# A change to a kernel

A Trainium2 kernel in raw Bass. Each change is traced through the code before it is run; then its result is given, and at the end why.

## The inputs

From the reference program:

~~~python
D_MODEL = 2048
BATCH = 1
SEQ = 256
DEPTH = 2
N_MIXERS = 2
N_MLA = (DEPTH + N_MIXERS - 1) // N_MIXERS
N_HGRN = DEPTH // N_MIXERS
RMS_EPS = 1e-6
MLA_HEADS = 16
Q_LORA = 512
KV_LORA = 512
QK_NOPE = 128
QK_ROPE = 64
QK_HEAD = QK_NOPE + QK_ROPE
V_HEAD = 128
MLA_A_DIM = Q_LORA + KV_LORA + QK_ROPE
ROPE_THETA = 10000.0
Q_BLOCK = 128
HGRN_HEADS = 16
HGRN_EXPAND = 128
HGRN_HEAD_V = D_MODEL // HGRN_HEADS
HGRN_FDIM = HGRN_HEADS * HGRN_EXPAND
HGRN_VDIM = HGRN_HEADS * HGRN_HEAD_V
HGRN_IN_DIM = 2 * HGRN_FDIM + 2 * HGRN_VDIM
CHUNK = 64
D_FF = 5632
CONV_W = 3
PLE_DIM = 256
kernel_name = 'hybrid_mla_hgrn2_convffn_ple'
_drawn_inputs = setup_inputs
def setup_inputs(seed: int = 0) -> dict:
    key = jax.random.key(seed)
    ks = jax.random.split(key, 26)
    x = jax.random.normal(ks[0], (BATCH, SEQ, D_MODEL), jnp.float32)
    p = jax.random.normal(ks[1], (DEPTH, BATCH, SEQ, PLE_DIM), jnp.float32)
    positions = (jnp.arange(SEQ, dtype=jnp.int32)[None, :] + jax.random.randint(ks[2], (BATCH, 1), 0, 4096, dtype=jnp.int32)).astype(jnp.int32)
    return {
        'x': x,
        'p': p,
        'positions': positions,
        'mix_norm': _gain(ks[3], (DEPTH, D_MODEL)),
        'ffn_norm': _gain(ks[4], (DEPTH, D_MODEL)),
        'ple_norm': _gain(ks[5], (DEPTH, D_MODEL)),
        'mla_w_a': _w(ks[6], (N_MLA, D_MODEL, MLA_A_DIM), D_MODEL),
        'mla_q_norm': _gain(ks[7], (N_MLA, Q_LORA)),
        'mla_w_uq': _w(ks[8], (N_MLA, Q_LORA, MLA_HEADS * QK_HEAD), Q_LORA),
        'mla_kv_norm': _gain(ks[9], (N_MLA, KV_LORA)),
        'mla_w_ukv': _w(ks[10], (N_MLA, KV_LORA, MLA_HEADS * (QK_NOPE + V_HEAD)), KV_LORA),
        'mla_qk_gain_q': _gain(ks[11], (N_MLA, QK_HEAD)),
        'mla_qk_gain_k': _gain(ks[12], (N_MLA, QK_HEAD)),
        'mla_w_o': _w(ks[13], (N_MLA, MLA_HEADS * V_HEAD, D_MODEL), MLA_HEADS * V_HEAD),
        'hgrn_lb_logits': 0.5 * jax.random.normal(ks[14], (DEPTH, HGRN_FDIM), jnp.float32),
        'hgrn_w_in': _w(ks[15], (N_HGRN, D_MODEL, HGRN_IN_DIM), D_MODEL),
        'hgrn_o_norm': _gain(ks[16], (N_HGRN, HGRN_VDIM)),
        'hgrn_w_o': _w(ks[17], (N_HGRN, HGRN_VDIM, D_MODEL), HGRN_VDIM),
        'ffn_w_in': _w(ks[18], (DEPTH, D_MODEL, 2 * D_FF), D_MODEL),
        'ffn_conv_w': _w(ks[19], (DEPTH, CONV_W, D_FF), CONV_W),
        'ffn_conv_b': 0.01 * jax.random.normal(ks[20], (DEPTH, D_FF), jnp.float32),
        'ffn_w_down': _w(ks[21], (DEPTH, D_FF, D_MODEL), D_FF),
        'ple_w_proj': _w(ks[22], (DEPTH, PLE_DIM, D_MODEL), PLE_DIM),
        'ple_w_gate': _w(ks[23], (DEPTH, D_MODEL, D_MODEL), D_MODEL),
    }
def setup_inputs(seed=0):
    import zlib
    import numpy as np
    out = dict(_drawn_inputs(seed))
    spreads = {}
    factors = {'mix_norm': 3.883,
     'ffn_norm': 3.09,
     'ple_norm': 8.0,
     'mla_q_norm': 8.0,
     'mla_kv_norm': 8.0,
     'mla_qk_gain_q': 8.0,
     'mla_qk_gain_k': 8.0,
     'hgrn_o_norm': 6.796,
     'ffn_conv_b': 8.0}
    for name, (base, spread) in spreads.items():
        noise = np.random.default_rng([zlib.crc32(name.encode()), seed]).standard_normal(out[name].shape)
        drawn = base * np.exp(spread * noise) if base else spread * noise
        out[name] = jnp.asarray(drawn.astype(out[name].dtype))
    for name, factor in factors.items():
        out[name] = (out[name] * factor).astype(out[name].dtype)
    return out
~~~

## The kernel

This version passes the check below. Parts that the changes do not touch are left out, as marked.

~~~python
from contextlib import ExitStack
import numpy as np
import concourse.bass as bass
from concourse import mybir
F32 = mybir.dt.float32
F32R = mybir.dt.float32r
I32 = mybir.dt.int32
ALU = mybir.AluOpType
ACT = mybir.ActivationFunctionType
AX = mybir.AxisListType
P = 128
T = 256
D = 2048
KT = D // P
HEADS = 16
PAIRS = HEADS // 2
LORA_T = 4
ROPE = 64
QK = 192
FF = 5632
FFT = FF // P
CH = 4
NCH = FFT // CH
# ... lines 24 to 29 stand in the diff
U_Q, U_K, U_V = 6, 4, 4
U_O = 16
U_F = 3 * FFT
U_PP, U_PG = 2, 16
U_H = 4 * HEADS
BASE = {}
_n = 0
for _name, _c in (("a", U_A), ("q", U_Q), ("k", U_K), ("v", U_V), ("o0", U_O), ("f0", U_F), ("pp0", U_PP), ("pg0", U_PG),
                  ("h", U_H), ("o1", U_O), ("f1", U_F), ("pp1", U_PP), ("pg1", U_PG)):
    BASE[_name] = _n
    _n += _c
UNITS = _n
# ... lines 42 to 50 left out
for _name, _c in (("mix", 2 * KT), ("ffn", 2 * KT), ("ple", 2 * KT), ("cq", 4), ("ckv", 4), ("gq_nope", 1), ("gq_pe", 1),
# ... lines 52 to 57 left out
class Lin:
    def __init__(self, c, k=0, i=None):
        self.c, self.k, self.i = c, k, i
    def __add__(self, n):
        return Lin(self.c + n, self.k, self.i)
    def __sub__(self, n):
        return Lin(self.c - n, self.k, self.i)
    def __mul__(self, n):
        return Lin(self.c * n, self.k * n, self.i)
    def slot(self, m):
        assert self.k % m == 0
        return self.c % m
    def rounds(self, m):
        assert self.k % m == 0
        return Lin(self.c // m, self.k // m, self.i)
    @property
    def moving(self):
        return self.i is not None and self.k != 0
    @property
    def v(self):
        return self.i * self.k + self.c if self.moving else self.c
def count(n):
    return n.v if isinstance(n, Lin) and n.moving else max(n.c if isinstance(n, Lin) else n, 0)
AHEAD = 4
ROPE_STEPS = 27
def ahead(n):
    return count(n + AHEAD) if isinstance(n, Lin) and n.moving or count(n) else 0
# ... lines 85 to 100 left out
def build(nc, wstream, x_t, p_t, positions, table, mats, masks, out):
    with ExitStack() as ctx:
# ... lines 103 to 126 left out
        sm = sb("sm", [4, T])
# ... lines 128 to 130 left out
        lvlmask = sb("lvlmask", [LEVELS * P + T], I32)
# ... lines 132 to 136 left out
        xb = sb("xb", [KT, 2 * T], F32R, zb)
# ... lines 138 to 174 left out
        ssb = sm[:].rearrange("p (a b) t -> p a b t", a=2)
# ... lines 176 to 202 left out
        cl = sb("cl", [LEVELS + 1, T], F32, zh)
        am = sb("am", [3, P], F32, zh)
        osq = sb("osq", [T], F32, zh)
# ... lines 206 to 210 left out
        bank = [ctx.enter_context(nc.psum_tensor(f"bank{k}", [P, 512], F32)) for k in range(8)]
# ... lines 212 to 248 left out
        s.c_log = sem("c_log")
# ... lines 250 to 294 left out
        s.z_ready = sem("z_ready")
# ... lines 296 to 302 left out
        s.cl_ready = sem("cl_ready")
# ... lines 304 to 307 left out
        s.lvl_done = sem("lvl_done")
        s.am_step = sem("am_step")
        s.am_cleared = sem("am_cleared")
        s.ho_done = sem("ho_done")
        s.osq_done = sem("osq_done")
        s.o_summed = sem("o_summed")
        s.o_log = sem("o_log")
        s.o_rstd = sem("o_rstd")
        s.o_step = sem("o_step")
        ahead_act = [s.o_log, s.exp_done, s.qk_log, s.pt_copied, s.pg_ready, s.ex_done]
        ahead_dve = [s.masked, s.ox_ready, s.qk_scaled, s.q_roped, s.am_step, s.o_step]
        ahead_pool = [s.pm_ready, s.cl_ready, s.h_added]
        ahead_pe = [s.turned, s.o_done, s.ho_done, s.qk_summed, s.scored, s.lvl_done]
        block = ctx.enter_context(nc.Block())
        xin = x_t.rearrange("(k p) t -> p k t", p=P)
        pin = p_t.rearrange("l (k p) t -> l p k t", p=P)
        def pairs(t, m):
            return bass.AP(t, 0, [[2 * T, P], [2 * m, T // (2 * m)], [T + m, 2], [1, m]])
        def vraw(m):
            return (sm, dsum)[(m // 4) % 2][:, m % 4, :]
        def conv_col(layer, tap, f):
            return f + (COLS["conv_w"] + (layer * 3 + tap) * FFT)
        @block.sync
        def _(sp):
            sp.dma_start(tab[:], table).then_inc(s.tab_in, 16)
            sp.dma_start(posi[:], positions.partition_broadcast(P).rearrange("p a t -> p (a t)")).then_inc(s.pos_in, 16)
            sp.dma_start(h[:, 0:4, :], xin[:, 0:4, :]).then_inc(s.x_in[0], 16)
            sp.dma_start(raw[:, 0, :], wstream[0]).then_inc(s.raw_in[0], 16)
            for k in range(1, 4):
                sp.dma_start(h[:, 4 * k:4 * k + 4, :], xin[:, 4 * k:4 * k + 4, :]).then_inc(s.x_in[k], 16)
            for u in range(1, 4):
                sp.dma_start(raw[:, u, :], wstream[u]).then_inc(s.raw_in[u], 16)
                if u == 1:
                    sp.dma_start(mat[:], mats).then_inc(s.mat_in, 16)
            sp.dma_start(lvlmask[:], masks).then_inc(s.mask_in, 16)
            def load(u):
                sp.wait_ge(s.lo_done, count((u - 4) * 2 + 2))
                src = wstream[bass.ds(u.v, 1)].rearrange("a p n -> p (a n)") if u.moving else wstream[u.c]
                sp.dma_start(raw[:, u.slot(4), :], src).then_inc(s.raw_in[u.slot(4)], 16)
# ... lines 347 to 367 left out
        def _(act):
# ... lines 369 to 373 left out
            def split(u, halves=(0, 1)):
                act.wait_ge(s.raw_in[u.slot(4)], count(u.rounds(4) * 16 + 16))
                for k in halves:
                    act.wait_ge(s.quarter_done, count((u - 2) * 4 + 2 * k + 2))
                    act.activation(whi[:, u.slot(2), k * 1024:(k + 1) * 1024], raw[:, u.slot(4), k * 1024:(k + 1) * 1024],
                                   ACT.Copy).then_inc(s.hi_done, 1)
            def copy_p1(tile, quarter):
                act.wait_ge(s.quarter_done, count(quarter))
                act.wait_ge(s.evacuated, count(tile - 3))
                act.activation(p1[:, tile.slot(4), :], bank[tile.slot(4)][:, T:2 * T], ACT.Copy).then_inc(s.p1_copied, 1)
            def x_upper(gain, xbuf, kt):
                act.activation(row(xbuf, kt)[:, 0:T], row(h, kt), ACT.Copy, scale=col(tab, kt + gain)).then_inc(s.x_hi, 1)
            def x_square(nn, kt):
# ... lines 387 to 389 left out
                act.activation(sqb[:, n.slot(2), :], row(h, kt), ACT.Square).then_inc(s.sq_done, 1)
# ... lines 391 to 404 left out
            for k in range(4):
                act.wait_ge(s.x_in[k], 16)
                for kt in range(4 * k, 4 * k + 4):
                    x_upper(COLS["mix"], xa, Lin(kt))
                if k == 0:
                    split(Lin(0))
            split(Lin(1))
            for kt in range(4):
                x_square(0, Lin(kt))
            def store_v(g):
                act.wait_ge(s.v_turned, count(g + 1))
                for t in range(2):
                    act.activation(vt[:, t, 512 * g:512 * g + 512], bank[4 + t][:], ACT.Copy).then_inc(s.v_stored, 1)
            for j in range(U_A):
                split(Lin(j + 2), (0,))
                copy_p1(Lin(j), Lin(4 * j + 4))
# ... lines 421 to 439 stand in the diff
                    act.activation(rc[:, 0, :], cln[:], ACT.Exp, scale=-0.5).then_inc(s.rc_ready, 1)
                    for k in range(4):
                        act.wait_ge(s.cn_ready, count(k + 1))
                        act.activation(xc[:, k, 0:T], c[:, k, :], ACT.Copy, scale=tab[:, COLS["cq"] + k:COLS["cq"] + k + 1]).then_inc(s.xc_hi, 1)
            act.wait_ge(s.c_ready, count(9))
            act.activation(skpe[:], c[:, 8, :], ACT.Square).then_inc(s.skpe_done, 1)
            tile = TILE["q"]
            for n, u in enumerate(range(BASE["q"], BASE["o0"])):
                if n == 0:
                    act.wait_ge(s.c_summed, count(2))
                    act.activation(cln[:], bank[5][:, T:2 * T], ACT.Ln, scale=1.0 / 512, bias=eps[:, 0:1]).then_inc(s.c_log, 1)
                    act.wait_ge(s.c_log, count(2))
                    act.activation(rc[:, 1, :], cln[:], ACT.Exp, scale=-0.5).then_inc(s.rc_ready, 1)
                for k in range(4):
                    copy_p1(Lin(tile), Lin(4 * u + k + 1))
# ... lines 455 to 465 left out
            def squares(pr):
                act.wait_ge(s.qk_summed, ahead(pr * 2))
                settle(pr)
                for src, dst in ((qn, sqq), (kn, sqk)):
                    act.activation(dst[:], two(src, pr), ACT.Square).then_inc(s.q_squared, 1)
                act.activation(sqp[:], row(qp, pr), ACT.Square).then_inc(s.q_squared, 1)
# ... lines 472 to 485 left out
            def attend(pr, ahead_rms, ahead_squares):
# ... lines 487 to 500 left out
                for a in range(2):
                    act.activation(row(xb, pr * 2 + a)[:, 0:T], bank[7][:, a * T:(a + 1) * T], ACT.Copy).then_inc(s.ox_hi, 1)
# ... lines 503 to 512 left out
            def out_proj(layer):
                xbuf, nn = ((xa, 1), (xb, 4))[layer]
                u0, t0 = BASE[f"o{layer}"], TILE[f"o{layer}"]
                with act.Fori(0, KT // 4) as i:
                    for k in range(4):
                        split(Lin(u0 + k + 2, 4, i), (0,))
                        copy_p1(Lin(t0 + k, 4, i), Lin(4 * u0 + 4 * k + 4, 16, i))
                        split(Lin(u0 + k + 2, 4, i), (1,))
                        xprep(nn, COLS["ffn"] + KT * layer, xbuf, Lin(k, 4, i), Lin(layer * H_PER_LAYER + k + 1, 4, i))
            def ffn_pair(layer, f, u, tile, par, cpar, first=False):
                split(u + 2, (0,))
                copy_p1(tile, u * 4 + 4)
# ... lines 525 to 533 left out
                copy_p1(tile + 1, u * 4 + 8)
# ... lines 535 to 537 left out
            def ffn(layer):
                u0, t0 = BASE[f"f{layer}"], TILE[f"f{layer}"]
                def operand(kt):
                    xprep((2, 5)[layer], COLS["ple"] + KT * layer, (xa, xb)[layer], Lin(kt), layer * H_PER_LAYER + 16 * NCH + kt + 1)
                for k in range(CH):
                    ffn_pair(layer, Lin(k), Lin(u0 + 2 * k), Lin(t0 + 2 * k), k % 2, 0, first=(k == 0))
                with act.Fori(0, (NCH - 1) // 2) as i:
                    for cc in range(2):
                        for k in range(CH):
# ... lines 547 to 549 left out
                            for m in range(4):
                                copy_p1(t + (2 + m), (u + 2) * 4 + m + 1)
# ... lines 552 to 555 left out
                for k in range(4):
                    for m in range(4):
                        copy_p1(Lin(t0 + 248 + 4 * k + m), Lin(4 * (u0 + 128 + k) + m + 1))
# ... lines 559 to 564 left out
            def ple(layer):
                u0, t0 = BASE[f"pp{layer}"], TILE[f"pp{layer}"]
                for k in range(2):
                    for m in range(8):
                        copy_p1(Lin(t0 + 8 * k + m), Lin(4 * (u0 + k) + m // 2 + 1))
# ... lines 570 to 575 left out
                def operand(kt):
                    xprep(3, COLS["mix"] + KT, xb, kt, kt + (H_PER_LAYER - 16 + 1))
                def body(i, k):
# ... lines 579 to 583 left out
                    copy_p1(tl, u * 4 + 4)
# ... lines 585 to 604 left out
            def levels(hd, a, b):
                for k in range(a, b):
                    n = hd * 8 + k
                    if k == 0:
                        act.wait_ge(s.log_done, count(hd + 1))
                        act.wait_ge(s.suf_cleared, count(hd + 1))
                    else:
                        act.wait_ge(s.sums_step, count(hd * 14 + 2 * k))
                    act.wait_ge(s.cl_ready, ahead(n - 1))
                    act.activation(ex[:, k % 2, :].rearrange("p (n g m) -> p n g m", g=2, m=1 << k), pairs(sufpre, 1 << k), ACT.Exp).then_inc(s.ex_done, 1)
            def head(hd, units, mix):
                u0, t0 = hd * 4 + BASE["h"], hd * 4 + TILE["h"]
                pv = hd - 1
                if mix:
                    levels(pv, LEAD, 4)
                if units:
                    split(u0 + 2, (0,))
                    copy_p1(t0, u0 * 4 + 4)
                    split(u0 + 2, (1,))
                if mix:
                    levels(pv, 4, 8)
                    act.wait_ge(s.hv_turned, count(pv + 1))
                    act.wait_ge(s.ho_done, ahead(pv))
                    act.activation(vtok[:], bank[4][:, 0:T].rearrange("p (a d) -> p a d", a=2), ACT.Copy).then_inc(s.hv_copied, 1)
                if units:
                    split(u0 + 3, (0,))
                    copy_p1(t0 + 1, u0 * 4 + 8)
                    split(u0 + 3, (1,))
# ... lines 633 to 654 stand in the diff
                    act.activation(oln[:], bank[6][:, 0:T], ACT.Ln, scale=1.0 / P, bias=eps[:, 0:1]).then_inc(s.o_log, 1)
                    act.wait_ge(s.o_log, ahead(pv + 1))
                    act.activation(rso[:], oln[:], ACT.Exp, scale=-0.5).then_inc(s.o_rstd, 1)
                    act.wait_ge(s.o_step, ahead(pv * 2 + 2))
# ... lines 659 to 667 stand in the diff
            copy_p1(t0, u0 * 4 + 4)
            split(u0 + 2, (1,))
            norm(3)
            split(u0 + 3, (0,))
            copy_p1(t0 + 1, u0 * 4 + 8)
            split(u0 + 3, (1,))
            split(u0 + 4, (0,))
            copy_p1(t0 + 2, u0 * 4 + 12)
            split(u0 + 4, (1,))
            act.wait_ge(s.z_ready, count(3))
            act.activation(sg[:, 0:3, :], fqg[:], ACT.Sigmoid).then_inc(s.sig_done, 1)
            act.activation(sg[:, 3, :], fqg[:, 0, :], ACT.Sigmoid, scale=-1.0).then_inc(s.sig_done, 1)
            act.preload_act_table_set("natural_log_exp_and_others")
            act.wait_ge(s.fl_ready, count(1))
# ... lines 682 to 690 stand in the diff
            out_proj(1)
            ffn(1)
            ple(1)
        @block.vector
        def _(dve):
            for a in ahead_dve:
                dve.sem_inc(a, AHEAD)
            def split(u, halves=(0, 1)):
                for k in halves:
                    dve.wait_ge(s.hi_done, count(u * 2 + k + 1))
                    cols = slice(k * 1024, (k + 1) * 1024)
                    dve.tensor_tensor(wlo[:, u.slot(2), cols], raw[:, u.slot(4), cols], whi[:, u.slot(2), cols].bitcast(F32),
                                      ALU.subtract).then_inc(s.lo_done, 1)
            def whole(tile, dst):
                dve.wait_ge(s.p1_copied, count(tile + 1))
                dve.tensor_tensor(dst, bank[tile.slot(4)][:, 0:T], p1[:, tile.slot(4), :], ALU.add).then_inc(s.evacuated, 1)
            def whole_scaled(tile, dst, nn, done):
                whole(tile, sm[:, tile.slot(4), :])
                scaled(tile, dst, nn, done)
            def scaled(tile, dst, nn, done):
                dve.wait_ge(s.evacuated, count(tile + 1))
                dve.wait_ge(s.rstd_ready, count(nn + 1))
                dve.tensor_tensor(dst, sm[:, tile.slot(4), :], rstd[:], ALU.mult).then_inc(done, 1)
            def to_residual(tile, n):
                dve.wait_ge(s.h_added, ahead(n - 3))
                whole(tile, dsum[:, n.slot(4), :])
# ... lines 717 to 765 left out
                dve.wait_ge(s.xc_hi, count(k + 1))
                dve.scalar_tensor_tensor(xc[:, k, T:2 * T], c[:, k, :], tab[:, COLS["cq"] + k:COLS["cq"] + k + 1], xc[:, k, 0:T].bitcast(F32),
                                         ALU.mult, ALU.subtract).then_inc(s.xc_ready, 1)
            dve.wait_ge(s.tab_in, 16)
            bounds()
            for kt in range(KT):
                xprep(0, COLS["mix"], xa, Lin(kt))
                if kt == 3:
                    split(Lin(0))
            split(Lin(1))
            bounds_rest()
            for j in range(U_A):
# ... lines 778 to 790 stand in the diff
                    for k in range(4):
                        c_lower(k)
            dve.wait_ge(s.c_ready, count(9))
            dve.tensor_scalar(kg[:], c[:, 8, :], tab[:, COLS["gk_pe"]:COLS["gk_pe"] + 1], None, ALU.mult).then_inc(s.kg_ready, 1)
            dve.wait_ge(s.rope_ready, 2)
            tile = TILE["q"]
            for n, u in enumerate(range(BASE["q"], BASE["o0"])):
                for k in range(4):
                    m = 4 * n + k
                    if m < 16:
                        dst = qn[:, m, :]
                    elif m < 24:
# ... lines 803 to 808 left out
                    whole(Lin(tile), dst)
# ... lines 810 to 867 left out
            def attend(pr, nxt):
# ... lines 869 to 877 left out
                for a in range(2):
                    dve.wait_ge(s.ox_hi, count(pr * 2 + 2))
                    dve.tensor_tensor(row(xb, pr * 2 + a)[:, T:2 * T], bank[7][:, a * T:(a + 1) * T], row(xb, pr * 2 + a)[:, 0:T].bitcast(F32),
# ... lines 881 to 884 left out
            dve.memset(sm[:], NEG).then_inc(s.masked, 1)
# ... lines 886 to 888 left out
            def out_proj(layer):
                xbuf, nn = ((xa, 1), (xb, 4))[layer]
# ... lines 891 to 910 left out
            def up_post(layer, f, tile, par):
                n = f + FFT * layer
                whole(tile, sm[:, tile.slot(4), :])
# ... lines 914 to 916 left out
                dve.tensor_tensor(hv[:, par, :], sm[:, tile.slot(4), :], slr[:, par, :], ALU.mult).then_inc(s.hid_done, 1)
# ... lines 918 to 922 left out
            def ffn(layer):
                u0, t0 = BASE[f"f{layer}"], TILE[f"f{layer}"]
                hb = layer * H_PER_LAYER + 16
                def operand(kt):
                    xprep((2, 5)[layer], COLS["ple"] + KT * layer, (xa, xb)[layer], Lin(kt))
# ... lines 928 to 968 left out
            def ple(layer):
                u0, t0 = BASE[f"pp{layer}"], TILE[f"pp{layer}"]
                for k in range(2):
                    for m in range(8):
                        whole(Lin(t0 + 8 * k + m), pp[:, 8 * k + m, :])
# ... lines 974 to 976 left out
                def operand(kt):
                    xprep(3, COLS["mix"] + KT, xb, kt)
# ... lines 979 to 1002 left out
            def sums(hd, a, b):
                for k in range(a, b):
                    m = 1 << k
                    sv = sufpre[:, 0:T].rearrange("p (n g m) -> p n g m", g=2, m=m)
                    pv_ = sufpre[:, T:2 * T].rearrange("p (n g m) -> p n g m", g=2, m=m)
                    nb = T // (2 * m)
                    dve.wait_ge(s.ex_done, ahead(hd * 8 + k + 1))
                    if k:
                        dve.wait_ge(s.sums_step, count(hd * 14 + 2 * k))
                    dve.tensor_tensor(sv[:, :, 0, :], sv[:, :, 0, :], pv_[:, :, 1, m - 1:m].to_broadcast([P, nb, m]), ALU.add).then_inc(s.sums_step, 1)
                    dve.wait_ge(s.sums_step, count(hd * 14 + 2 * k + 1))
                    dve.tensor_tensor(pv_[:, :, 1, :], pv_[:, :, 1, :], pv_[:, :, 0, m - 1:m].to_broadcast([P, nb, m]), ALU.add).then_inc(s.sums_step, 1)
            def place_level(k):
                m = 1 << k
                b, o = (6, k * P) if k < 4 else (7, (k - 4) * P)
                dve.copy_predicated(bass.AP(am, m, [[3 * P, P], [2 * P, 2], [2 * m, P // (2 * m)], [1, m]]),
# ... lines 1019 to 1026 stand in the diff
            def head(hd, units, mix):
                u0, t0 = hd * 4 + BASE["h"], hd * 4 + TILE["h"]
                pv = hd - 1
                if mix:
                    sums(pv, LEAD, 4)
                if units:
                    split(u0 + 2, (0,))
                    dve.wait_ge(s.z_ready, count(hd * 4 - 3))
                    whole(t0, sm[:, t0.slot(4), :])
                    split(u0 + 2, (1,))
                if mix:
                    sums(pv, 4, 7)
                    dve.wait_ge(s.diag_done, count(pv + 1))
                    dve.wait_ge(s.ho_done, ahead(pv))
                    dve.sem_inc(s.gate_dve)
# ... lines 1042 to 1065 stand in the diff
                    dve.tensor_tensor(oy[:, 0, :], bank[4][:, T:2 * T], rso[:], ALU.mult).then_inc(s.o_step, 1)
                    dve.wait_ge(s.o_step, ahead(pv * 2 + 1))
                    dve.wait_ge(s.qg_ready, count(pv * 2 + 2))
                    dve.scalar_tensor_tensor(oy[:, 1, :], oy[:, 0, :], col(tab, pv + COLS["o_norm"]), gs[:], ALU.mult,
# ... lines 1070 to 1079 stand in the diff
                dve.wait_ge(s.sig_done, count(hd * 2 + 1))
                dve.wait_ge(s.log_done, count(hd))
                dve.tensor_scalar(fl[:], sg[:, 0, :], lb_col(3, hd), lb_col(2, hd), ALU.mult, ALU.add).then_inc(s.fl_ready, 1)
                dve.wait_ge(s.sig_done, count(hd * 2 + 2))
                dve.wait_ge(s.cl_ready, ahead(hd * 8))
                dve.wait_ge(s.diag_done, count(hd))
                dve.tensor_scalar(kq[:, 0:T], sg[:, 3, :], lb_col(3, hd), None, ALU.mult).then_inc(s.k_ready, 1)
                dve.wait_ge(s.ex_done, ahead(hd * 8))
                dve.wait_ge(s.sums_step, count(hd * 14))
                dve.memset(sufpre[:, 0:T], 0.0).then_inc(s.suf_cleared, 1)
            dve.wait_ge(s.h_added, ahead(H_PER_LAYER))
            dve.memset(am[:], 0.0).then_inc(s.am_cleared, 1)
# ... lines 1092 to 1101 left out
        def _(pool):
# ... lines 1103 to 1107 left out
            def xsquare(nn, kt):
# ... lines 1109 to 1113 left out
                else:
                    pool.wait_ge(s.sq_added, count(n))
                    pool.tensor_tensor(sqacc[:], sqacc[:], sqb[:, n.slot(2), :], ALU.add).then_inc(s.sq_added, 1)
            def to_residual(tile, n, kt):
# ... lines 1118 to 1120 left out
                pool.tensor_tensor(row(h, kt), row(h, kt), dsum[:, n.slot(4), :], ALU.add).then_inc(s.h_added, 1)
# ... lines 1122 to 1157 left out
            def xsquare_add(nn, kt):
# ... lines 1159 to 1161 left out
                pool.tensor_tensor(sqacc[:], sqacc[:], sqb[:, n.slot(2), :], ALU.add).then_inc(s.sq_added, 1)
# ... lines 1163 to 1205 left out
                            xsquare_add(nn, kt)
            out_proj(0)
            ffn(0)
            ple(0)
            def scaled(tile, dst, ready, n):
                pool.wait_ge(s.evacuated, count(tile + 1))
                pool.wait_ge(s.rstd_ready, count(4))
                pool.tensor_tensor(dst, sm[:, tile.slot(4), :], rstd[:], ALU.mult).then_inc(ready, 1)
            def decayed(hd, a, b):
                for k in range(a, b):
                    m = 1 << k
                    pool.wait_ge(s.ex_done, ahead(hd * 8 + k + 1))
# ... lines 1218 to 1224 stand in the diff
                t0 = hd * 4 + TILE["h"]
                pv = hd - 1
                if mix:
                    decayed(pv, LEAD, 4)
                if units:
                    pool.wait_ge(s.sig_done, count(hd * 2))
                    scaled(t0, fqg[:, 0, :], s.z_ready, hd * 4)
                if mix:
                    decayed(pv, 4, 8)
                if units:
                    scaled(t0 + 1, fqg[:, 1, :], s.z_ready, hd * 4)
                    scaled(t0 + 2, fqg[:, 2, :], s.z_ready, hd * 4)
                    pool.wait_ge(s.z_ready, count(hd * 4 + 3))
                    pool.wait_ge(s.sig_done, count(hd * 2 + 1))
# ... lines 1239 to 1247 stand in the diff
            with pool.Fori(0, HEADS - 1) as i:
                head(Lin(1, 1, i), True, True)
            head(Lin(HEADS), False, True)
            out_proj(1)
            ffn(1)
            ple(1)
        @block.tensor
        def _(pe):
            for a in ahead_pe:
                pe.sem_inc(a, AHEAD)
            def unit(u, K, tile, rhs, need=None, blocks=range(16)):
                for b in blocks:
                    kt, t = b % K, b // K
                    if b % 8 == 0:
                        pe.wait_ge(s.lo_done, count(u * 2 + b // 8 + 1))
                    if kt == 0:
                        pe.wait_ge(s.evacuated, count(tile + (t - 3)))
                    if need is not None and t == 0:
                        pe.wait_ge(need[0], need[1] + kt + 1)
                    x = rhs(kt)
                    dst = bank[(tile + t).slot(4)]
                    w = slice(b * P, (b + 1) * P)
                    pe.matmul(dst[:, 0:2 * T], whi[:, u.slot(2), w], x, start=(kt == 0), stop=False, skip_group_check=True)
                    mm = pe.matmul(dst[:, 0:T], wlo[:, u.slot(2), w], x[:, 0:T], start=False, stop=(kt == K - 1), skip_group_check=True)
                    if b % 4 == 3:
                        mm.then_inc(s.quarter_done, 1)
            def norm_sum(nn):
                pe.wait_ge(s.sq_added, count(16 * nn + 16))
                pe.matmul(bank[4][:, 0:T], ones, sqacc[:], start=True, stop=True).then_inc(s.norm_summed, 1)
            def of(buf):
                return lambda kt: buf[:, kt, :]
            def turn_v(g):
                pe.wait_ge(s.evacuated, count(TILE["v"] + 4 * g + 4))
                pe.wait_ge(s.v_stored, count(2 * g))
                for t in range(2):
                    for k in range(4):
                        mm = pe.transpose(bank[4 + t][:, k * P:(k + 1) * P], vraw(4 * g + k)[:, t * P:(t + 1) * P], ident)
# ... lines 1285 to 1297 stand in the diff
                if n < U_Q:
                    unit(Lin(u), 4, Lin(tile), of(xc), (s.xc_ready, 0) if n == 0 else None)
                else:
                    unit(Lin(u), 4, Lin(tile), lambda kt: xc[:, 4 + kt, :], (s.xc_ready, 4) if n == U_Q else None)
                tile += 4
                if n == 0:
                    pe.wait_ge(s.kg_ready, count(1))
                    pe.matmul(bank[6][:, 0:T], rot, kg[:], start=True, stop=True).then_inc(s.k_rotated, 1)
                g = n - (U_Q + U_K) - 1
                if g >= 0:
                    turn_v(g)
            turn_v(3)
# ... lines 1310 to 1366 left out
            def out_proj(layer):
                u0, t0 = BASE[f"o{layer}"], TILE[f"o{layer}"]
                with pe.Fori(0, KT // 4) as i:
                    for k in range(4):
                        unit(Lin(u0 + k, 4, i), 16, Lin(t0 + k, 4, i), of((xb, xa)[layer]), (s.ox_ready, 16 * layer + AHEAD) if k == 0 else None)
            def ffn(layer):
                u0, t0 = BASE[f"f{layer}"], TILE[f"f{layer}"]
                x, nn = ((xa, 1), (xb, 4))[layer]
                for k in range(2 * CH):
                    unit(Lin(u0 + k), 16, Lin(t0 + k), of(x), (s.x_ready, 16 * nn) if k == 0 else None)
                    if k == 0:
                        norm_sum(nn)
                with pe.Fori(0, (NCH - 1) // 2) as i:
                    for cc in range(2):
                        for k in range(CH):
                            u = Lin(u0 + 8 + 12 * cc + 3 * k, 24, i)
                            t = Lin(t0 + 8 + 24 * cc + 6 * k, 48, i)
                            unit(u, 16, t, of(x))
                            unit(u + 1, 16, t + 1, of(x))
                            pe.wait_ge(s.hid_ready, count(Lin(FFT * layer + 4 + 4 * cc, 8, i)))
                            unit(u + 2, 4, t + 2, lambda kt, c=cc: hid[:, c, kt, :])
                for k in range(4):
                    pe.wait_ge(s.hid_ready, count(FFT * layer + FFT))
                    unit(Lin(u0 + 128 + k), 4, Lin(t0 + 248 + 4 * k), lambda kt: hid[:, 0, kt, :])
            def ple(layer):
                u0, t0 = BASE[f"pp{layer}"], TILE[f"pp{layer}"]
                pe.wait_ge(s.p_ready, count(layer + 1))
                for k in range(2):
                    unit(Lin(u0 + k), 2, Lin(t0 + 8 * k), lambda kt: pts2[:, kt, :])
                norm_sum((2, 5)[layer])
                u0, t0 = BASE[f"pg{layer}"], TILE[f"pg{layer}"]
                with pe.Fori(0, KT // 4) as i:
                    for k in range(4):
                        unit(Lin(u0 + k, 4, i), 16, Lin(t0 + k, 4, i), of((xa, xb)[layer]), (s.x_ready, (32, 80)[layer]) if k == 0 else None)
# ... lines 1401 to 1403 left out
            def head(hd, units, mix):
                u0, t0 = hd * 4 + BASE["h"], hd * 4 + TILE["h"]
                pv = hd - 1
                first = (s.x_ready, 48) if not mix else None
                if units:
                    unit(u0, 16, t0, of(xb), first)
                    if not mix:
                        norm_sum(3)
                if mix:
                    pe.wait_ge(s.z_ready, count(pv * 4 + 4))
                    pe.wait_ge(s.o_step, ahead(pv * 2))
                    pe.transpose(bank[4][:, 0:P], vtr[:, 0:P], ident)
                    pe.transpose(bank[4][:, P:2 * P], vtr[:, P:2 * P], ident).then_inc(s.hv_turned, 1)
                    pe.wait_ge(s.k_ready, count(pv + 1))
                    pe.wait_ge(s.qg_ready, count(pv * 2 + 1))
                    pe.wait_ge(s.am_step, ahead(pv * 9))
                    for t in range(2):
# ... lines 1421 to 1433 stand in the diff
                    pe.wait_ge(s.o_step, ahead(pv * 2))
# ... lines 1435 to 1446 stand in the diff
                    pe.wait_ge(s.cl_ready, ahead(pv * 8 + k + 1))
                    if k == 0:
                        pe.wait_ge(s.o_log, ahead(pv))
                    if k == LEVELS:
                        pe.wait_ge(s.am_step, ahead(pv * 9 + 1))
                        mm = pe.matmul(bank[5][:, T:T + P], cl[:, k, 0:P], cl[:, k, P:T], start=True, stop=True, skip_group_check=True)
                    else:
                        bk, o = (6, k * P) if k < 4 else (7, (k - 4) * P)
                        for t in range(2):
                            half = cl[:, k, t * P:(t + 1) * P].rearrange("p (n g m) -> p n g m", g=2, m=m)[:, :, 1, :]
                            mm = pe.matmul(bank[bk][:, o + t * 64:o + (t + 1) * 64], cl[:, k, t * P:(t + 1) * P], half, start=True, stop=True,
                                           skip_group_check=True)
                mm.then_inc(s.lvl_done, 1)
            head(Lin(0), True, False)
            with pe.Fori(0, HEADS - 1) as i:
                head(Lin(1, 1, i), True, True)
            head(Lin(HEADS), False, True)
            out_proj(1)
            ffn(1)
            ple(1)
def _tiles(w, cols):
    k = w.shape[0] // P
# ... lines 1469 to 1475 left out
def _wstream(i):
    units = []
    w_a = i["mla_w_a"][0]
    pe_cols = np.arange(1024, 1088)
    for j in range(8):
        units.append(_full(w_a, _tile_cols(j)))
    units.append(_full(w_a, np.concatenate([pe_cols, pe_cols])))
# ... lines 1483 to 1487 left out
    for w, cols in ((w_uq, q), (w_ukv, k), (w_ukv, v)):
        units += [_many(w, cols[n:n + 4]) for n in range(0, len(cols), 4)]
    def ffn(layer):
# ... lines 1491 to 1496 left out
        for f in range(CH):
            units.extend(pair(f))
        for chunk in range(1, NCH):
            for j in range(CH):
                units.extend(pair(chunk * CH + j))
                units.append(down(chunk - 1, j))
        for j in range(CH):
            units.append(down(NCH - 1, j))
        for j in range(2):
            units.append(_many(i["ple_w_proj"][layer], [_tile_cols(8 * j + t) for t in range(8)]))
        for m in range(KT):
            units.append(_full(i["ple_w_gate"][layer], _tile_cols(m)))
    units += [_full(i["mla_w_o"][0], _tile_cols(m)) for m in range(KT)]
    ffn(0)
    w_in = i["hgrn_w_in"][0]
    for n in range(HEADS):
        for part in (1, 0, 3, 2):
            units.append(_full(w_in, _tile_cols(part * HEADS + n)))
    units += [_full(i["hgrn_w_o"][0], _tile_cols(m)) for m in range(KT)]
    ffn(1)
    assert len(units) == UNITS
    return np.stack(units)
# ... lines 1519 to 1539 left out
def _level_masks():
    out = []
    s = np.arange(P)[:, None]
    for k in range(LEVELS):
# ... lines 1544 to 1568 left out
~~~

## The check

Each version is built for the chip and then run in the instruction-level simulator with its race detector on. The run must end, and the outputs must be finite and agree with the reference within bounds. A version can fail by a data race, a semaphore race, a deadlock, NaN or inf, wrong values, a read of memory that it has not written, or a refusal by the build. The simulator fills memory that was never written with NaN and refuses most reads of bytes that still belong to an earlier tile.

## Change 1, to the kernel above

~~~diff
--- before.py
+++ after.py
@@ -24,6 +24,7 @@
 UNIT = 16 * P
 EPS = 1e-6
 LEVELS = 7
+GROUPS = ((0, 4), (4, 6), (6, 8))
 LEAD = 3
 NEG = -1.0e30
 U_A = 9
@@ -421,19 +422,19 @@
                 split(Lin(j + 2), (1,))
                 for kt in {0: range(4, 10), 1: range(10, KT)}.get(j, ()):
                     x_square(0, Lin(kt))
-                if j == 1:
+                if j == 2:
                     act.wait_ge(s.eps_set, 1)
                     norm(0)
-                for m in {0: (), 1: (0, 1), 8: ()}.get(j, (j,)):
+                for m in {0: (), 1: (), 2: (0, 1, 2), 8: ()}.get(j, (j,)):
                     act.wait_ge(s.c_ready, count(m + 1))
                     act.wait_ge(s.cacc_done, count(m - 1))
                     act.activation(csq[:, m % 2, :], c[:, m, :], ACT.Square).then_inc(s.csq_done, 1)
-                if j == 6:
+                if j == 4:
                     act.wait_ge(s.rope_step, count(ROPE_STEPS))
                     act.activation(sinb[:], rr[:, 0, 3, :], ACT.Sin).then_inc(s.rope_ready, 1)
                     act.activation(cosb[:], rr[:, 1, 3, :], ACT.Sin).then_inc(s.rope_ready, 1)
                     act.preload_act_table_set("natural_log_exp_and_others")
-                if j == 5:
+                if j == 6:
                     act.wait_ge(s.c_summed, count(1))
                     act.activation(cln[:], bank[5][:, 0:T], ACT.Ln, scale=1.0 / 512, bias=eps[:, 0:1]).then_inc(s.c_log, 1)
                     act.wait_ge(s.c_log, count(1))
@@ -633,22 +634,24 @@
                     split(u0 + 4, (0,))
                     copy_p1(t0 + 2, u0 * 4 + 12)
                     split(u0 + 4, (1,))
-                if mix:
-                    act.wait_ge(s.ho_done, ahead(pv + 1))
-                    act.activation(osq[:], bank[4][:, T:2 * T], ACT.Square).then_inc(s.osq_done, 1)
-                if units:
                     act.wait_ge(s.z_ready, count(hd * 4 + 3))
                     act.wait_ge(s.qg_ready, count(hd * 2))
                     act.wait_ge(s.k_ready, count(hd))
                     act.activation(sg[:, 0:3, :], fqg[:], ACT.Sigmoid).then_inc(s.sig_done, 1)
                     act.activation(sg[:, 3, :], fqg[:, 0, :], ACT.Sigmoid, scale=-1.0).then_inc(s.sig_done, 1)
                     act.preload_act_table_set("natural_log_exp_and_others")
+                if mix:
+                    act.wait_ge(s.ho_done, ahead(pv + 1))
+                    act.activation(osq[:], bank[4][:, T:2 * T], ACT.Square).then_inc(s.osq_done, 1)
+                if units:
                     act.wait_ge(s.fl_ready, count(hd + 1))
                     act.wait_ge(s.cl_ready, ahead(hd * 8))
                     act.wait_ge(s.sums_step, count(hd * 14))
                     act.activation(sufpre[:, T:2 * T], fl[:], ACT.Ln).then_inc(s.log_done, 1)
                     levels(hd, 0, 1)
                     split(u0 + 5, (0,))
+                    copy_p1(t0 + 3, u0 * 4 + 16)
+                    split(u0 + 5, (1,))
                     levels(hd, 1, LEAD)
                 if mix:
                     act.wait_ge(s.o_summed, count(pv + 1))
@@ -659,9 +662,6 @@
                     act.wait_ge(s.ox_ready, ahead(pv + (16 - 1)))
                     settle(pv)
                     act.activation(row(xa, pv)[:, 0:T], oy[:, 1, :], ACT.Copy).then_inc(s.ox_hi, 1)
-                if units:
-                    copy_p1(t0 + 3, u0 * 4 + 16)
-                    split(u0 + 5, (1,))
             act.preload_act_table_set("natural_log_exp_and_others")
             u0, t0 = Lin(BASE["h"]), Lin(TILE["h"])
             split(u0 + 2, (0,))
@@ -682,9 +682,9 @@
             act.activation(sufpre[:, T:2 * T], fl[:], ACT.Ln).then_inc(s.log_done, 1)
             levels(Lin(0), 0, 1)
             split(u0 + 5, (0,))
-            levels(Lin(0), 1, LEAD)
             copy_p1(t0 + 3, u0 * 4 + 16)
             split(u0 + 5, (1,))
+            levels(Lin(0), 1, LEAD)
             with act.Fori(0, HEADS - 1) as i:
                 head(Lin(1, 1, i), True, True)
             head(Lin(HEADS), False, True)
@@ -778,13 +778,13 @@
                 split(Lin(j + 2), (0,))
                 whole(Lin(j), sm[:, j % 4, :])
                 split(Lin(j + 2), (1,))
-                for m in {0: (), 1: (0, 1)}.get(j, (j,)):
+                for m in {0: (), 1: (), 2: (0, 1, 2)}.get(j, (j,)):
                     scaled(Lin(m), c[:, m, :], 0, s.c_ready)
                 if j in (0, 3):
                     rotary(j // 3)
                 if j == 3:
                     assert rope[0] == ROPE_STEPS
-                if j == 5:
+                if j == 6:
                     for k in range(4):
                         dve.wait_ge(s.csq_done, count(k + 1))
                         c_scale(k, 0, 1)
@@ -1019,8 +1019,8 @@
                                     lvlmask[:, k * P:(k + 1) * P].rearrange("p (t n m) -> p t n m", t=2, m=m),
                                     bank[b][:, o:o + P].rearrange("p (t n m) -> p t n m", t=2, m=m)).then_inc(s.am_step, 1)
             def place_levels(pv, a, b):
-                dve.wait_ge(s.lvl_done, ahead(pv * 2 + (1 if a == 0 else 2)))
-                for k in range(a, b):
+                dve.wait_ge(s.lvl_done, ahead(pv * len(GROUPS) + GROUPS.index((a, b)) + 1))
+                for k in range(a, min(b, LEVELS)):
                     dve.wait_ge(s.am_step, ahead(pv * 9 + k + 1))
                     dve.sem_inc(s.gate_dve)
                     place_level(k)
@@ -1042,24 +1042,30 @@
                     dve.copy_predicated(bass.AP(am, 0, [[3 * P, P], [2 * P, 2], [1, P]]),
                                         lvlmask[:, LEVELS * P:].rearrange("p (t n) -> p t n", t=2),
                                         bank[5][:, 0:T].rearrange("p (t n) -> p t n", t=2)).then_inc(s.am_step, 1)
-                    place_levels(pv, 0, 4)
+                    place_levels(pv, *GROUPS[0])
                 if units:
                     split(u0 + 3, (0,))
                     dve.wait_ge(s.z_ready, count(hd * 4 - 2))
                     whole(t0 + 1, sm[:, (t0 + 1).slot(4), :])
                     split(u0 + 3, (1,))
                 if mix:
-                    place_levels(pv, 4, LEVELS)
-                    dve.wait_ge(s.am_step, ahead(pv * 9 + 8))
-                    dve.tensor_copy(am[:, 1, :], bank[5][:, T:T + P]).then_inc(s.am_step, 1)
+                    place_levels(pv, *GROUPS[1])
                 if units:
                     split(u0 + 4, (0,))
                     dve.wait_ge(s.z_ready, count(hd * 4 - 1))
                     whole(t0 + 2, sm[:, (t0 + 2).slot(4), :])
+                if mix:
+                    place_levels(pv, *GROUPS[2])
+                    dve.wait_ge(s.am_step, ahead(pv * 9 + 8))
+                    dve.tensor_copy(am[:, 1, :], bank[5][:, T:T + P]).then_inc(s.am_step, 1)
+                if units:
                     split(u0 + 4, (1,))
                     gates(hd)
                     sums(hd, 0, 1)
                     split(u0 + 5, (0,))
+                    dve.wait_ge(s.z_ready, count(hd * 4))
+                    whole(t0 + 3, sm[:, (t0 + 3).slot(4), :])
+                    split(u0 + 5, (1,))
                     sums(hd, 1, LEAD)
                 if mix:
                     dve.wait_ge(s.o_rstd, count(pv + 1))
@@ -1070,10 +1076,6 @@
                                              ALU.mult).then_inc(s.o_step, 1)
                     dve.wait_ge(s.ox_hi, count(pv + (16 + 1)))
                     dve.tensor_tensor(row(xa, pv)[:, T:2 * T], oy[:, 1, :], row(xa, pv)[:, 0:T].bitcast(F32), ALU.subtract).then_inc(s.ox_ready, 1)
-                if units:
-                    dve.wait_ge(s.z_ready, count(hd * 4))
-                    whole(t0 + 3, sm[:, (t0 + 3).slot(4), :])
-                    split(u0 + 5, (1,))
             def lb_col(k, hd):
                 return col(lb[:, k, :], hd)
             def gates(hd):
@@ -1218,7 +1220,7 @@
                     if k == 0:
                         pool.wait_ge(s.k_ready, count(hd + 1))
                         pool.wait_ge(s.qg_ready, count(hd * 2 + 1))
-                        pool.wait_ge(s.lvl_done, ahead(hd * 2))
+                        pool.wait_ge(s.lvl_done, ahead(hd * len(GROUPS)))
                     pool.tensor_tensor(cl[:, k, :].rearrange("p (n g m) -> p n g m", g=2, m=m), ex[:, k % 2, :].rearrange("p (n g m) -> p n g m", g=2, m=m),
                                        pairs(kq, m), ALU.mult).then_inc(s.cl_ready, 1)
             def head(hd, units, mix):
@@ -1239,9 +1241,10 @@
                     pool.wait_ge(s.cl_ready, ahead(hd * 8))
                     pool.wait_ge(s.diag_done, count(hd))
                     pool.tensor_tensor(kq[:, T:2 * T], fqg[:, 1, :], sg[:, 1, :], ALU.mult).then_inc(s.qg_ready, 1)
-                    decayed(hd, 0, LEAD)
+                    decayed(hd, 0, 1)
                     pool.wait_ge(s.hv_turned, count(hd))
                     scaled(t0 + 3, vtr[:], s.z_ready, hd * 4)
+                    decayed(hd, 1, LEAD)
                     pool.wait_ge(s.o_step, ahead(hd * 2))
                     pool.tensor_tensor(gs[:], fqg[:, 2, :], sg[:, 2, :], ALU.mult).then_inc(s.qg_ready, 1)
             head(Lin(0), True, False)
@@ -1285,13 +1288,14 @@
                 mm.then_inc(s.v_turned, 1)
             for j in range(U_A):
                 unit(Lin(j), 16, Lin(j), of(xa), (s.x_ready, 0) if j == 0 else None)
-                if j == 2:
+                if j == 3:
                     pe.wait_ge(s.mat_in, 16)
                     norm_sum(0)
-                if j == 4:
+                if j == 5:
                     pe.wait_ge(s.cacc_done, count(4))
                     pe.matmul(bank[5][:, 0:T], ones, cacc[:, 0, :], start=True, stop=True).then_inc(s.c_summed, 1)
             pe.wait_ge(s.cacc_done, count(8))
+            pe.wait_ge(s.c_log, count(1))
             pe.matmul(bank[5][:, T:2 * T], ones, cacc[:, 1, :], start=True, stop=True).then_inc(s.c_summed, 1)
             tile = TILE["q"]
             for n, u in enumerate(range(BASE["q"], BASE["o0"])):
@@ -1421,13 +1425,17 @@
                         mm = pe.matmul(bank[5][:, t * P:(t + 1) * P], kq[:, t * P:(t + 1) * P], kq[:, T + t * P:T + (t + 1) * P], start=True, stop=True,
                                        skip_group_check=True)
                     mm.then_inc(s.diag_done, 1)
-                    level_scores(pv, 0, 4)
+                    level_scores(pv, *GROUPS[0])
                 if units:
                     unit(u0 + 1, 16, t0 + 1, of(xb))
                 if mix:
-                    level_scores(pv, 4, 8)
+                    level_scores(pv, *GROUPS[1])
                 if units:
                     unit(u0 + 2, 16, t0 + 2, of(xb))
+                if mix:
+                    level_scores(pv, *GROUPS[2])
+                if units:
+                    unit(u0 + 3, 16, t0 + 3, of(xb), None, range(8))
                 if mix:
                     pe.wait_ge(s.am_step, ahead(pv * 9 + 9))
                     pe.wait_ge(s.hv_copied, count(pv + 1))
@@ -1435,12 +1443,10 @@
                     pe.matmul(bank[4][:, T:2 * T], vtok[:, 0, :], am[:, 0:2, :], start=True, stop=False, skip_group_check=True)
                     pe.matmul(bank[4][:, T + P:2 * T], vtok[:, 1, :], am[:, 2, :], start=False, stop=True, skip_group_check=True).then_inc(s.ho_done, 1)
                 if units:
-                    unit(u0 + 3, 16, t0 + 3, of(xb), None, range(8))
+                    unit(u0 + 3, 16, t0 + 3, of(xb), None, range(8, 16))
                 if mix:
                     pe.wait_ge(s.osq_done, count(pv + 1))
                     pe.matmul(bank[6][:, 0:T], ones, osq[:], start=True, stop=True).then_inc(s.o_summed, 1)
-                if units:
-                    unit(u0 + 3, 16, t0 + 3, of(xb), None, range(8, 16))
             def level_scores(pv, a, b):
                 for k in range(a, b):
                     m = 1 << k
~~~

### Trace

1. The diff, in order.
 - `GROUPS = ((0, 4), (4, 6), (6, 8))`: level groups.
 - ACT phase A: `norm(0)` moves to j=2, squares of c 0 to 2 to j=2, Sin to j=4, first `c_log` to j=6.
 - ACT head: sigmoids move before the `osq` square; `copy_p1(t0 + 3)` and `split(u0+5,(1,))` move before `levels(hd, 1, LEAD)`. The head 0 prologue gets the same order.
 - DVE phase A: `scaled` 0 to 2 at j=2, `c_scale` at j=6.
 - DVE `place_levels`: `lvl_done` counts three per head. Head: groups placed after tiles t0, t0+1, t0+2; `whole(t0+3)` earlier.
 - Pool: `lvl_done` times three; `scaled(t0+3)` after `decayed(hd,0,1)`.
 - PE: `norm_sum(0)` after unit 3, first c sum (bank 5) after unit 5, new `c_log` wait; head: three `level_scores` calls (banks 6, 7, 5), ho matmuls (bank 4) inside unit u0+3, o sum (bank 6) after it.

2. Phase A norm. Does ACT at j=2 wait for something it must itself feed? `norm_sum(0)` follows unit 3, which needs `lo_done` 7 and 8. DVE does `split(3)` at j=1, and ACT split it at j=1 behind `quarter_done` 6 and 8, both from unit 1. Tile 3 needs `evacuated` 0. The sixteen squares are issued by ACT by j=1. DVE issues `split(4)` and `whole(2)` before `scaled(0)`, so neither engine holds unit 3 back. The `sm` slots of tiles 0, 1, 2 are 0, 1, 2, and slot 0 is rewritten only at j=4. No cycle.

3. The c squares. At j=2, m=2 needs `c_ready` 3 (DVE j=2) and `cacc_done` 1, for slot 0 of `csq`. Pool needs `csq_done` 1, already given. Pool's exact loop is left out. The same slot formula and wait hold as before.

4. Sin at j=4 waits `rope_step` 27. DVE calls `rotary(1)` at j=3, and the assertion there fixes 27. ACT has issued its j=3 work by then. The Ln at j=6 comes after the preload of the natural-log set, so the table order holds. The addresses of `sinb` and `cosb` are left out, so nothing is claimed about aliasing.

5. First c sum: PE after unit 5 waits `cacc_done` 4. Square m=3 is issued at ACT j=3. ACT j=6 then gets `c_summed` 1, and DVE j=6 has already issued `scaled(6)`, which ACT's square m=6 needs. The new `pe.wait_ge(s.c_log, count(1))` is met by that Ln, which needs no later PE instruction. It orders the Ln's read of `bank[5][:, 0:T]` before the write to `bank[5][:, T:2 * T]`. Closed.

6. Counts of `lvl_done`. `level_scores` ends with one `mm.then_inc(s.lvl_done, 1)`, so three increments per head. For pv=0, DVE waits 4+1, 4+2, 4+3; for pv=7, 4+22 to 4+24; for pv=15, 4+46 to 4+48. Pool waits `ahead(hd * 3)`: zero for head 0, 4+3 for head 1. These agree, and the initial `AHEAD` is 4. Pool therefore rewrites `cl` only after all three groups of the previous head.

7. Counts of `am_step`. The diagonal gives 1, levels 0 to 3 give 2 to 5, levels 4 and 5 give 6 and 7, level 6 gives 8, the copy gives 9. `range(6, min(8, 7))` is just 6. PE's `ahead(pv * 9 + 9)` is met after the last copy.

8. Is there a cycle in the new head order? For hd=1, pv=0: ACT's sigmoids need `z_ready` 7, so pool needs `evacuated` for t0+2. DVE reaches that after group (4, 6), which needs PE's second group, which needs `cl_ready` 6+4. Pool gets those from `ex` issued by ACT before its split(u0+3). No edge returns to the sigmoids. ACT's `osq` needs `ho_done`, which needs unit u0+3's first half, `hv_copied` (ACT, earlier) and DVE's last copy, which precedes `gates`. ACT's `copy_p1(t0+3)` needs the second half of that unit, which needs DVE's `split(u0+3,(1,))`, earlier. `levels(hd,0,1)` needs `cl_ready` 8-1+4, all of the previous head. Pool's `scaled(t0+3)` needs `whole(t0+3)`, which DVE issues after `sums(hd,0,1)` alone. The loop advances. For hd=16 only the mix parts remain, with the same order. Closed.

9. Buffers of the moved sigmoids. `sg` is overwritten after `qg_ready` hd*2 and `k_ready` hd, which cover pool's and DVE's reads of the previous head. `fl` waits `log_done`. `kq` halves wait `cl_ready` and `diag_done`. `vtr` waits `hv_turned` hd. Closed.

10. PSUM banks of the three groups. The printed map, in both PE and DVE, is `(6, k * P) if k < 4 else (7, (k - 4) * P)`. Group (0, 4) is bank 6. Group (4, 6) is bank 7, columns 0 to 255. Group (6, 8) begins with level 6, also bank 7, columns 256 to 383, then level 7 in bank 5. Earlier, levels 4 to 6 were one group, read only after one increment following all of them. Now DVE starts `copy_predicated` from bank 7 after the second increment, while level 6 has yet to be written to bank 7.

11. What orders PE's level 6 write after DVE's reads of levels 4 and 5? PE waits only `s.cl_ready, ahead(pv * 8 + k + 1)` at k=6; the `o_log` wait is for k=0, the `am_step` wait for k=LEVELS, after the level 6 matmuls. For pv=0 that is `cl_ready` 11. It comes from pool's `decayed(pv, 4, 8)`, fed by ACT's `levels(pv, 4, 8)` and DVE's `sums(pv, 4, 7)`, and the sums precede the placing in DVE's stream. So this edge runs the wrong way round.

12. Does unit u0+2, between the two groups, supply the edge? Its waits are `lo_done` for u0+2, whose second split DVE issues before `sums(pv, 4, 7)`, and `evacuated` at t0-1, a tile of the previous head. Neither requires DVE's `place_levels(pv, 4, 6)`. DVE's `gate_dve` increments are not waited on in the printed PE code. DVE may be late in `split(u0 + 3, (1,))` while PE completes unit u0+2 and writes level 6.

13. Is a disjoint column range enough? No. The Trainium skill's PSUM page says that a TensorE write and a VectorE read of one bank and quadrant collide even at disjoint columns, and that such accesses must be guarded by bank. All 128 partitions are used on both sides. In typical timing unit u0+2 may separate the two, but length is no ordering. Level 7 in bank 5 has its guard, `am_step` at `pv * 9 + 1`, though its columns too are apart from the diagonal's; level 6 has none.

14. Other banks. Bank 6: level 0 waits `o_log`, and the o sum follows the `am_step` +9 wait on PE. Bank 4: the ho matmuls wait `hv_copied`, and the next transposes wait `o_step`. Bank 5: the next diagonal waits `am_step` at `pv * 9`. These hold.

15. Weighing. Synchronisation counts and progress hold; the visible fault is bank 7, first met with pv=0 in the looped heads: PE's level 6 write against DVE's reads of levels 4 and 5, unordered. Values would likely be right in simulated timing, so an ordering check is what meets it. Forecast: a data race in the form of a PSUM bank conflict.

Verdict before the run: it fails with a data race (chance of passing: 17 in 100).

### Result

The version failed with a data race.

~~~text
PsumBankConflict: PSUM bank conflict (core 0): DVE READ(bank7) and the earlier PE WRITE(bank7) both use PSUM bank 7, partitions 0-31, and nothing orders them: the earlier instruction is PE instruction #6544 and engine DVE is only synchronized with PE instructions through #6511.
Prior Instruction I-12745 :  PE Matmult wait:S[cl_ready]>=R[PE_tmp_12742] out=[dt.float32@bank7_set+256:[[512, 128], [1, 64]]] in=[dt.float32@cl_116_set+1600:[[2048, 128], [1, 64]], dt.float32@cl_116_set+1536:[[2048, 128], [1, 128]]] start_tensor_calc=True stop_tensor_calc=True tile_size=(128, 128) tile_position=(0, 0) 
Current Instruction I-6239 : DVE CopyPredicated out=[dt.float32@am_117_set+16:[[384, 128], [256, 2], [32, 4], [1, 16]]] in=[dt.int32@lvlmask_63_set+512:[[1152, 128], [1, 128]], dt.float32@bank7_set:[[512, 128], [1, 128]]]  update:S[am_step]++1
~~~

## Trying a fix

Steps 10 to 13 found this. PE's `bank7_set+256` write with `cl_116_set+1600` is level 6's first half; DVE's `am_117_set+16` marks level 4. PE #6544 lies beyond DVE's #6511. A wait on `am_step` +7 guards level 6 and keeps all three groups.

~~~diff
--- before.py
+++ after.py
@@ -1454,4 +1454,6 @@
                     if k == 0:
                         pe.wait_ge(s.o_log, ahead(pv))
+                    if k == GROUPS[2][0]:
+                        pe.wait_ge(s.am_step, ahead(pv * 9 + 7))
                     if k == LEVELS:
                         pe.wait_ge(s.am_step, ahead(pv * 9 + 1))
~~~

The diagonal and levels 0 to 5 give seven `am_step` increments, so both bank 7 reads end before level 6 is written. DVE reaches them needing only unit u0+1 and the second `lvl_done`, both earlier on PE, so no cycle appears. Increment 8 needs the third `lvl_done`, after the new wait. The main risk is a later fault in the moved gate or output code that this conflict hid. Chance of passing: 84 in 100.

The patched version passed the check.

The run confirms that the wait closes the bank 7 race without a deadlock; it was not run on a chip. The patch cures the fault. It gives up the overlap of level 6's matmuls with DVE's placing of levels 4 and 5. "needing only unit u0+1 and the second `lvl_done`" holds for PE's work alone: DVE also waits for `hi_done`, `p1_copied` and `z_ready`. `GROUPS` as `((0, 4), (4, 7), (7, 8))` would be another place to mend, untested.

## Why change 1 failed

The deciding rule, from the Trainium skill's PSUM page, is to guard PSUM by bank and quadrant, not by column. Before the change, levels 4 to 7 shared one `lvl_done` increment, so DVE read bank 7 only after PE had written level 6 there. On a chip, an actual overlap gives `PSUM_COLLISION` and mostly wrong reads; whether it happens depends on timing (not run).

The trace in hindsight. Steps 10 to 13 decided it, and they hold. A side remark of step 8 is false. It says "`levels(hd,0,1)` needs `cl_ready` 8-1+4, all of the previous head". That is 11, seven of eight products; all eight is 12, which ACT's preceding wait `ahead(hd * 8)` asks for, so the conclusion of step 8 stands. In step 12, `evacuated` at t0-1 is a count: the last tile that it covers is t0-2, also of the previous head, so that conclusion stands too. Steps 3 and 4 touched left-out lines and said so. Step 12 on `gate_dve` covers only printed PE code; the message confirms that no edge existed. "Values would likely be right" in step 15 is a guess that no run tested. The pass of the patched version bears out the progress and counts of steps 6 to 8 in the simulator.

To carry over. When a group of PSUM results is split so that its reader starts earlier, list the bank and the quadrants of every member. A later member that another engine writes into a bank and quadrant that may already be being read needs a wait on that reader, a place in the group that the reader waits for, or another bank or quadrant, even if its columns are disjoint.
